# A change to a kernel

A Trainium2 kernel in Tile for eight cores. Each change is traced through the code before it is run; then its result is given, and at the end why.

## The inputs

From the reference program:

~~~python
D_MODEL = 1024
BATCH = 1
SEQ = 2048
DEPTH = 1
M_HEADS = 4
M_QK_DIM = 128
M_V_DIM = 256
M_QK_WIDTH = M_HEADS * M_QK_DIM
M_WIDTH = M_HEADS * M_V_DIM
G_HEADS = 8
G_QK_DIM = 128
G_V_DIM = 128
G_WIDTH = G_HEADS * G_V_DIM
CONV_WIDTH = 4
MIX_WIDTH = M_WIDTH + G_WIDTH
CHUNK = 64
EPS = 1e-6
IN_SPLITS = (M_QK_WIDTH, M_QK_WIDTH, M_WIDTH, M_WIDTH, M_WIDTH, M_HEADS, M_HEADS,
             3 * G_WIDTH, G_WIDTH, G_HEADS, G_HEADS)
IN_COLS = sum(IN_SPLITS)
kernel_name = "hymba_style_mlstm_gdn_hybrid"
_drawn_inputs = setup_float32
def setup_float32(seed: int = 0) -> dict:
    key = jax.random.key(0)
    ks = jax.random.split(key, 13)
    f32 = jnp.float32
    x = jax.random.normal(ks[0], (BATCH, SEQ, D_MODEL), f32)
    attn_norm = 1.0 + 0.02 * jax.random.normal(ks[1], (DEPTH, D_MODEL), f32)
    w_in = jax.random.normal(ks[2], (DEPTH, D_MODEL, IN_COLS), f32) * (D_MODEL ** -0.5)
    m_i_bias = 0.1 * jax.random.normal(ks[3], (DEPTH, M_HEADS), f32)
    m_f_bias = (jnp.linspace(3.0, 6.0, M_HEADS, dtype=f32)[None, :]
                + 0.1 * jax.random.normal(ks[4], (DEPTH, M_HEADS), f32))
    m_out_norm = 1.0 + 0.02 * jax.random.normal(ks[5], (DEPTH, M_WIDTH), f32)
    g_conv = jax.random.normal(ks[6], (DEPTH, CONV_WIDTH, 3 * G_WIDTH), f32) * (CONV_WIDTH ** -0.5)
    g_a_log = jnp.log(jax.random.uniform(ks[7], (DEPTH, G_HEADS), f32, 1.0, 16.0))
    dt = jnp.exp(jax.random.uniform(ks[8], (DEPTH, G_HEADS), f32, np.log(1e-3), np.log(1e-1)))
    g_dt_bias = dt + jnp.log(-jnp.expm1(-dt))
    g_out_norm = 1.0 + 0.02 * jax.random.normal(ks[9], (DEPTH, G_V_DIM), f32)
    w_out = jax.random.normal(ks[10], (DEPTH, MIX_WIDTH, D_MODEL), f32) * (MIX_WIDTH ** -0.5)
    final_norm = 1.0 + 0.02 * jax.random.normal(ks[11], (D_MODEL,), f32)
    return {"x": x, "attn_norm": attn_norm, "w_in": w_in, "m_i_bias": m_i_bias,
            "m_f_bias": m_f_bias, "m_out_norm": m_out_norm, "g_conv": g_conv,
            "g_a_log": g_a_log, "g_dt_bias": g_dt_bias, "g_out_norm": g_out_norm,
            "w_out": w_out, "final_norm": final_norm}
def setup_float32(seed=0):
    import zlib
    import numpy as np
    out = dict(_drawn_inputs(seed))
    spreads = {}
    factors = {'attn_norm': 3.353,
     'm_i_bias': 200.0,
     'm_out_norm': 135.992,
     'g_out_norm': 79.476,
     'final_norm': 22.525}
    for name, (base, spread) in spreads.items():
        noise = np.random.default_rng([zlib.crc32(name.encode()), seed]).standard_normal(out[name].shape)
        drawn = base * np.exp(spread * noise) if base else spread * noise
        out[name] = __import__('jax').numpy.asarray(drawn.astype(out[name].dtype))
    for name, factor in factors.items():
        out[name] = (out[name] * factor).astype(out[name].dtype)
    return out
def setup_inputs():
    return {k: jnp.asarray(v).astype(jnp.bfloat16) for k, v in setup_float32(0).items()}
~~~

## The kernel

This version passes the check below. Parts that the changes do not touch are left out, as marked.

~~~python
import math
from contextlib import ExitStack
import concourse.bass as bass
from concourse import mybir
from concourse.libnrt import PhysicalAddress, logical_to_physical_core_id
from concourse.replica_groups import get_dma_mask_from_physical
F32 = mybir.dt.float32
BF = mybir.dt.bfloat16
I32 = mybir.dt.int32
I16 = mybir.dt.int16
AF = mybir.ActivationFunctionType
OP = mybir.AluOpType
EPS = 1e-6
ALL = [list(range(8))]
LNC = -0.5 * math.log(128.0)
NEG = -1.0e9
def input_shard_spec():
    return {}
def kernel(tc, ins, outs):
    nc = tc.nc
    out = outs[0]
    ctx = ExitStack()
    V, A, G, T, SP = nc.vector, nc.scalar, nc.gpsimd, nc.tensor, nc.sync
    pid = nc.partition_id()
    h = pid // 2
    half = pid % 2
    with ExitStack() as ctx:
        cp = ctx.enter_context(tc.tile_pool(name="const", bufs=1))
        pp = ctx.enter_context(tc.tile_pool(name="psum", bufs=2, space=bass.MemoryType.PSUM))
        def C(shape, dt, name):
            return cp.tile(shape, dt, name=name)
        wp = ctx.enter_context(tc.tile_pool(name="work", bufs=2, reuse_waits="tile"))
        gctx = ExitStack()
        gp = gctx.enter_context(tc.tile_pool(name="grp", bufs=2, reuse_waits="tile"))
        wo = [C([128, 8, 1024], BF, f"wo{i}") for i in range(2)]
        def PS(shape, tag, dt=F32):
            return pp.tile(shape, dt, name=tag, tag=tag, bufs=dict(pp=3, sv=1, ek=2, rec=2)[tag])
        x = ins["x"][0]
        xv = x.rearrange("(j2 q r s) d -> q r j2 s d", j2=2, q=2, r=8)
        xs = [C([128, 1024], BF, f"xs{i}") for i in range(2)]
        nhalf = C([128, 4], F32, "nhalf")
        V.memset(nhalf[:], -0.5)
        dummy = C([128, 1], F32, "dummy")
        A.activation(dummy[:], nhalf[:, 0:1], AF.Square)
        gb = wo[1][:, 0, :]
        def load_x(eng, i, j2):
            eng.dma_start(out=xs[i][j2 * 64 : j2 * 64 + 64, :],
                          in_=xv[i, bass.ds(pid, 1), j2].rearrange("o s d -> (o s) d"))
        load_x(SP, 0, 0)
        load_x(A, 0, 1)
        SP.dma_start(out=gb, in_=ins["attn_norm"][0].partition_broadcast(128))
        load_x(A, 1, 1)
        load_x(SP, 1, 0)
        win = ins["w_in"][0].rearrange("(k p) c -> p k c", p=128)
        wgt = C([128, 8, 24], BF, "wgt")
        bia = C([128, 24], BF, "bia")
        V.memset(bia[:], 0.0)
        wG = C([128, 8, 512], BF, "wG")
        def load_wg(i):
            base = (5128, 4104, 6152, 7176)[i]
            return SP.dma_start(out=wG[:, :, i * 128 : (i + 1) * 128],
                                in_=win[:, :, bass.ds(pid * 128 + base, 128)])
        load_wg(0)
        SP.dma_start(out=wgt[:, :, 0:8], in_=win[:, :, 4096:4104])
        SP.dma_start(out=wgt[:, :, 8:24], in_=win[:, :, 8200:8216])
        gno = C([128, 1], BF, "gno")
        mno = C([128, 2], BF, "mno")
# ... lines 68 to 70 left out
        for b in range(3):
            SP.dma_start(out=cwT[:, b, :], in_=cwv[bass.ds(pid * 128, 128), b, :])
        SP.dma_start(out=alog[:], in_=ins["g_a_log"][0].partition_broadcast(128))
        SP.dma_start(out=bia[:, 16:24], in_=ins["g_dt_bias"][0].partition_broadcast(128))
        SP.dma_start(out=bia[:, 0:4], in_=ins["m_i_bias"][0].partition_broadcast(128))
        SP.dma_start(out=bia[:, 4:8], in_=ins["m_f_bias"][0].partition_broadcast(128))
        def early_loads():
            return [load_wg(1), load_wg(2)]
        wM = C([128, 8, 1024], BF, "wM")
        wov = ins["w_out"][0].rearrange("(k p) c -> p k c", p=128)
        def behind(trigger, loads):
            for ld in loads:
                tc.add_manual_dep(
                    ld.ins, trigger.ins.name,
                    mybir.DependencyInfo(mybir.DependencyClass.Sync, mybir.DependencyReason.DATA),
                    reason="weights needed later leave the DMA queues to the gather of x",
                )
        def later(ins, earlier):
            tc.add_manual_dep(
                ins.ins, earlier.ins.name,
                mybir.DependencyInfo(mybir.DependencyClass.NoSync, mybir.DependencyReason.SCHED_ONLY),
                reason="keep the queue of this engine free for more urgent work",
            )
        def late_loads():
            loads = [load_wg(3)]
            loads.append(SP.dma_start(out=gno[:], in_=ins["g_out_norm"].rearrange("o d -> d o")))
            loads.append(SP.dma_start(out=mno[:], in_=ins["m_out_norm"][0, bass.ds(h * 256, 256)].rearrange("(c p) -> p c", p=128)))
            for i, base in ((1, 512), (0, 0)):
                loads.append(SP.dma_start(out=wM[:, :, i * 128 : (i + 1) * 128],
                                          in_=win[:, :, bass.ds(h * 128 + base, 128)]))
            for i, base in enumerate((1024, 2048, 3072)):
                loads.append(SP.dma_start(out=wM[:, :, 256 + i * 256 : 512 + i * 256],
                                          in_=win[:, :, bass.ds(h * 256 + base, 256)]))
            for i in range(4):
                loads.append(SP.dma_start(out=wo[i // 2][:, (i % 2) * 4 : (i % 2) * 4 + 4, :],
                                          in_=wov[:, i * 4 : (i + 1) * 4, :]))
            return loads
        identb = C([128, 128], BF, "identb")
        G.memset(identb[:], 0.0)
        G.affine_select(out=identb[:], in_=identb[:], compare_op=OP.not_equal, fill=1.0, base=0,
                        pattern=[[-1, 128]], channel_multiplier=1)
        srcT = [wo[1][:, 4 + i, :].rearrange("p (k j s) -> p k j s", j=2, k=8) for i in range(2)]
        xnT = C([128, 4, 8, 8, 64], BF, "xnT")
        identf = C([128, 128], F32, "identf")
        V.tensor_copy(identf[:], identb[:])
# ... lines 116 to 120 left out
        par = C([128, 8], F32, "par")
        ji = C([128, 32], I32, "ji")
        hf = C([128, 1], F32, "hf")
        rm = C([128, 2], F32, "rm")
        G.iota(ji[:, 0:8], pattern=[[0, 4], [1, 2]], base=0, channel_multiplier=0)
        G.memset(rm[:], 0.0)
        G.affine_select(out=rm[:], in_=rm[:], compare_op=OP.is_ge, fill=1.0, base=63,
                        pattern=[[0, 2]], channel_multiplier=-1)
        V.tensor_copy(par[:], ji[:, 0:8])
        V.tensor_copy(hf[:], par[:, bass.ds(pid, 1)])
        V.tensor_tensor(rm[:, 0:1], rm[:, 0:1], hf[:], op=OP.is_equal)
# ... lines 132 to 140 left out
        SEL = C([128, 16, 128], BF, "SEL")
        pi = C([128, 32], I32, "pi")
        pf = C([128, 32], F32, "pf")
        jf = C([128, 32], F32, "jf")
# ... lines 145 to 158 left out
        diag = C([128, 3, 4, 128], BF, "diag")
        cwf = C([128, 3, 4], F32, "cwf")
        Npd = C([128, 8, 128], BF, "Npd")
        Td = C([128, 8, 128], BF, "Td")
        Zf = C([128, 8, 128], BF, "Zf")
# ... lines 164 to 192 left out
        def own_gates(i):
            V.tensor_copy(srcT[i][:, :, 1], tps[i][:, :, 1, :])
            for k in range(8):
                T.matmul(gog[:, i, :], lhsT=srcT[i][:, k].rearrange("p j s -> p (j s)"), rhs=wgt[:, k, :],
                         start=(i == 0 and k == 0), stop=(i == 1 and k == 7), skip_group_check=True)
        ssxs, xn_ = [], []
        warm = PS([128, 512], "pp")
        def warm_up():
            T.matmul(warm[:], lhsT=identb[:], rhs=xn_[0][:, 0:512], start=True, stop=True)
# ... lines 202 to 235 left out
        for j2 in range(2):
# ... lines 237 to 241 left out
        for c, (lo, w) in enumerate(((0, 0), (8, 0), (4, 1), (16, 0))):
# ... lines 243 to 248 left out
        with tc.collective(replica_groups=ALL, shared_outs=[xnT[:], grcv], sems=6, stream="x") as cc:
# ... lines 250 to 263 left out
            for i, snd in enumerate(sends):
                cc.wait_inc(cc.sems[i], incs[i], acquire=[grcv if snd is None else snd[0]])
        for t_ in (Npd, Td, Zf):
            last_setup = G.memset(t_[:], 0.0)
# ... lines 268 to 273 left out
        hpe = T.partition_id() % 2
        def xm(jj, k, lo, n):
            return xnF[:, bass.ds(hpe * 2 + jj, 1), k, lo : lo + n].rearrange("p o f -> p (o f)")
        coef = C([128, 2], F32, "coef")
# ... lines 278 to 296 left out
        Q = C([128, 5, 16], F32, "Q")
# ... lines 298 to 302 left out
        QH = C([128, 5, 8], F32, "QH")
# ... lines 304 to 314 left out
        RFB = C([128, 2, 128], BF, "RFB")
        RFm = C([128, 128], BF, "RFm")
        RFm2 = RFm[:].unsqueeze(1).to_broadcast([128, 2, 128])
        egq = C([128, 16], F32, "egq")
        def split3(src, i, n):
            V.tensor_copy(S3[:, i, 0:n], src)
            V.tensor_tensor(X32[:, 0:n], src, S3[:, i, 0:n], op=OP.subtract)
            V.tensor_copy(S3[:, i, 32 : 32 + n], X32[:, 0:n])
            V.tensor_tensor(S3[:, i, 64 : 64 + n], X32[:, 0:n], S3[:, i, 32 : 32 + n], op=OP.subtract)
            rps = PS([128, 128], "ek", BF)
            T.transpose(rps[:], S3[:, i, :], identb[:])
            return rps
        logs = []
        def gate_math():
            yield 0, 6000
            gr2 = grcv.rearrange("p (a b) f -> p b a f", b=2)
            V.tensor_tensor(gr2[:, 0], gr2[:, 0], gr2[:, 1], op=OP.add)
            gr3 = gr2[:, 0].rearrange("p a (j c) -> p a j c", c=4)
            pre4 = pre[:].rearrange("p c (j a) -> p c a j", a=4)
            for c in range(4):
                V.tensor_scalar(pre4[:, c], gr3[:, :, :, c], b4[:, c : c + 1], None, op0=OP.add)
            V.scalar_tensor_tensor(ab[:], z2, -1.0, z2, op0=OP.mult, op1=OP.max)
            later(A.activation(ab[:], ab[:], AF.Exp, scale=-1.0), tanh_ins[0])
            A.activation(ab[:], ab[:], AF.Ln, bias=1.0)
            V.scalar_tensor_tensor(ab[:], z2, 0.0, ab[:], op0=OP.max, op1=OP.add)
            logs.append(V.tensor_tensor(L2[:], ab[:], coef[:].unsqueeze(2).to_broadcast([128, 2, 16]), op=OP.mult))
            later(A.activation(beta[:], pre[:, 1, :], AF.Tanh, scale=0.5), tanh_ins[0])
            yield 0, 4000
            cps = PS([128, 2, 32], "ek")
# ... lines 344 to 349 left out
            V.tensor_scalar(RFB[:, 0, :], rps[:], -1.0, None, op0=OP.mult)
            V.tensor_scalar(beta[:], beta[:], 1.0, 0.5, op0=OP.add, op1=OP.mult)
            V.tensor_scalar(nga[:], gcol, -1.0, LNC, op0=OP.mult, op1=OP.add)
            A.activation(eg2[:], cs[:, :, 16:32], AF.Exp)
            V.tensor_tensor(kex[:], gl, gcol, op=OP.subtract)
# ... lines 355 to 357 left out
        def stab_math():
            V.tensor_tensor_scan(inc[:], one16[:], cs[:, 1, 0:16], 0.0, op0=OP.mult, op1=OP.add)
            V.tensor_tensor(Q[:, 2, :], inc[:], cs[:, 1, 0:16], op=OP.subtract)
            V.tensor_tensor(Q[:, 2, :], Q[:, 2, :], cs[:, 0, 0:16], op=OP.add)
            V.tensor_tensor(Q[:, 0, :], pre[:, 0, :], Q[:, 2, :], op=OP.subtract)
            yield 0, 1200
# ... lines 364 to 379 left out
            A.activation(wsd[:], wsd[:], AF.Exp)
            V.tensor_scalar(emt[:], Mh, -1.0, None, op0=OP.mult)
            yield 100, 2500
            rps = split3(emt[:], 1, 8)
            A.copy(RFm[:], rps[:])
            A.activation(fin[:], Mph, AF.Exp, scale=-1.0, bias=QH[:, 3, 0:1])
            V.tensor_tensor(emt[:], emt[:], Bh, op=OP.subtract)
            V.tensor_scalar(emt[:], emt[:], 41.0, None, op0=OP.min)
            A.activation(emt[:], emt[:], AF.Exp, scale=2.0, bias=lneps[:])
            V.tensor_scalar(ub[:], uh, LNC, None, op0=OP.add)
            V.tensor_scalar(mpb[:], Mph, LNC, None, op0=OP.add)
            yield 100, 0
        def tri_consts():
            later(V.tensor_scalar(pi[:], pi[:], 31, None, op0=OP.bitwise_and), logs[0])
            V.tensor_copy(pf[:], pi[:])
            V.tensor_copy(jf[:], ji[:])
            V.tensor_tensor(low[:], pf[:], jf[:], op=OP.is_gt)
            V.tensor_tensor(up[:], pf[:], jf[:], op=OP.is_lt)
            V.tensor_tensor(Ic[:], pf[:], jf[:], op=OP.is_equal)
            V.tensor_tensor(pi[:], pi[:], ji[:], op=OP.bitwise_xor)
            V.tensor_copy(pf[:], pi[:])
            for l in range(6):
                V.tensor_scalar(ge[:, l, :], pf[:], float(2**l), None, op0=OP.is_ge)
            V.tensor_tensor(ge[:, 0:5, :], ge[:, 0:5, :], ge[:, 1:6, :], op=OP.subtract)
            V.tensor_tensor(m0[:], ge[:, 0, :], low[:], op=OP.mult)
            for l in range(1, 5):
                V.tensor_tensor(mU[:, l, :], ge[:, l, :], up[:], op=OP.mult)
            yield 0, 0
        cb = [C([128, 516], BF, f"cb{b}") for b in range(3)]
        S32 = [C([128, 128], F32, f"S32_{i}") for i in range(2)]
        Sb = [C([128, 128], BF, f"Sb_{i}") for i in range(2)]
# ... lines 411 to 415 left out
        def gdn_kqv(g):
            kqT = gp.tile([128, 4, 2, 128], BF, name="kqT", bufs=4)
            vT = gp.tile([128, 4, 128], BF, name="vT", bufs=4)
            sqs = []
            def proj(b):
                ps = PS([128, 512], "pp")
                for k in range(8):
                    T.matmul(ps[:], lhsT=wG[:, k, b * 128 : (b + 1) * 128],
                             rhs=xnF[:, g, k, :], start=(k == 0), stop=(k == 7))
                    if k == 3:
                        yield 1050, 0
                if g == 0:
                    V.memset(cb[b][:, 0:3], 0.0)
                else:
                    V.tensor_copy(cb[b][:, 0:3], cb[b][:, 512:515])
                A.copy(cb[b][:, 3:515], ps[:])
                yield 1050, 0
            def conv(b):
                p2 = PS([128, 512], "pp")
                for t in range(4):
                    T.matmul(p2[:], lhsT=diag[:, b, t, :], rhs=cb[b][:, t : t + 512],
                             start=(t == 0), stop=(t == 3))
                th = wp.tile([128, 512], BF, name="th")
                tanh_ins.append(A.activation(th[:], p2[:], AF.Tanh, scale=0.5))
                dst = kqT[:, :, b, :] if b < 2 else vT[:]
                st[g]["silu"] = V.scalar_tensor_tensor(dst, th[:].rearrange("p (c f) -> p c f", c=4), 1.0,
                                       p2[:].rearrange("p (c f) -> p c f", c=4), op0=OP.add, op1=OP.mult)
                if b < 2:
                    sq = wp.tile([128, 4, 128], BF, name="sq", tag="sq", bufs=2)
                    G.tensor_tensor(sq[:], kqT[:, :, b, :], kqT[:, :, b, :], op=OP.mult)
                    sqs.append(sq)
            def norm2(b, ssq):
                for c in range(4):
                    T.matmul(ssq[:, c : c + 1], lhsT=sqs[b][:, c, :], rhs=onec[:], start=True, stop=True)
            yield from proj(0)
            yield from proj(1)
            conv(0)
            yield 1050, 0
            yield from proj(2)
            conv(1)
            yield 1050, 0
            conv(2)
            ssq = PS([128, 4], "rec")
            norm2(0, ssq)
            rk = gp.tile([128, 4], F32, name="rk", bufs=4)
            V.tensor_scalar(rk[:], ssq[:], 4 * EPS, None, op0=OP.add)
            G.tensor_tensor(rk[:], rk[:], nhalf[:], op=OP.pow)
            yield 1050, 0
            st[g].update(kqT=kqT, vT=vT, rk=rk, norm=norm2)
        def gdn_norm(g):
            yield 0, 2000
            ssq = PS([128, 4], "rec")
            st[g]["norm"](1, ssq)
            eq = gp.tile([128, 4], F32, name="eq", bufs=4)
            V.tensor_scalar(eq[:], ssq[:], 4 * EPS, EPS, op0=OP.add, op1=OP.mult)
            st[g].update(eq=eq)
            yield 100, 0
        def gdn_z(g):
            zt = gp.tile([128, 4, 128], BF, name="zt", bufs=4)
            zp = PS([128, 4, 128], "pp")
            for c in range(4):
                for k in range(8):
                    T.matmul(zp[:, c, :], lhsT=xnF[:, g, k, c * 128 : (c + 1) * 128],
                             rhs=wG[:, k, 384:512], start=(c == 0 and k == 0), stop=(c == 3 and k == 7),
                             skip_group_check=True)
                yield 540, 0
            th = wp.tile([128, 4, 128], BF, name="thz", tag="th")
            A.activation(th[:], zp[:], AF.Tanh, scale=0.5)
            V.scalar_tensor_tensor(zt[:], th[:], 1.0, zp[:], op0=OP.add, op1=OP.mult)
            st[g]["zt"] = zt
            yield 0, 0
        sup = [{} for _ in range(2)]
        def blocks(t, b):
            return t[32 * b : 32 * b + 32, :, 32 * b : 32 * b + 32]
        def bc8(m):
            return m.unsqueeze(1).to_broadcast([m.shape[0], 8, 32])
        def gdn_pre(g):
            kqT, vT, rk = st[g]["kqT"], st[g]["vT"], st[g]["rk"]
            u = sup[g // 2]
            if g % 2 == 0:
                u["Np"] = gp.tile([128, 8, 128], BF, name="Np", bufs=2)
            Np = u["Np"]
            o = 4 * (g % 2)
            sc = gp.tile([128, 4, 4], F32, name="sc", bufs=4)
            sc0 = V.tensor_tensor(sc[:, 0, :], beta[:, g * 4 : g * 4 + 4], rk[:], op=OP.mult)
            later(sc0, st[g]["silu"])
            V.tensor_scalar(sc[:, 1, :], sc[:, 0, :], 0.5, None, op0=OP.mult)
            V.scalar_tensor_tensor(sc[:, 2, :], sc[:, 0, :], -1.0, rk[:], op0=OP.mult, op1=OP.mult)
            V.tensor_tensor(sc[:, 3, :], sc[:, 2, :], eg[:, g * 4 : g * 4 + 4], op=OP.mult)
            AT = gp.tile([128, 4, 128], BF, name="AT", bufs=4)
            for c in range(4):
                cc = g * 4 + c
                E = PS([128, 512], "ek")
# ... lines 509 to 513 left out
                EN = wp.tile([128, 128], BF, name="EN")
                EA = wp.tile([128, 128], BF, name="EA")
# ... lines 516 to 522 left out
        def gdn_rows(g):
            kqT, vT, sc, u, o = st[g]["kqT"], st[g]["vT"], st[g]["sc"], sup[g // 2], 4 * (g % 2)
            if g % 2 == 0:
                u["kan"] = gp.tile([128, 8, 128], BF, name="kan", bufs=1)
# ... lines 527 to 530 left out
            EW = wp.tile([128, 4, 128], BF, name="EW", tag="th")
# ... lines 532 to 537 left out
            ke = gp.tile([128, 4, 128], BF, name="ke", bufs=4)
            vb = gp.tile([128, 4, 128], BF, name="vb", bufs=4)
            def bc(a):
                return a.unsqueeze(2).to_broadcast([128, 4, 128])
# ... lines 542 to 546 left out
        def gdn_solve(s_):
            u = sup[s_]
            Np = u["Np"]
            Ra = u["Ra"] = gp.tile([128, 8, 128], BF, name="Ra")
# ... lines 551 to 554 left out
            Tc = gp.tile([128, 8, 32], BF, name="Tc", bufs=1)
            Rc = gp.tile([128, 8, 32], BF, name="Rc", bufs=1)
            Zc = gp.tile([128, 8, 32], BF, name="Zc", bufs=1)
# ... lines 558 to 561 left out
            V.tensor_tensor(Tc[:], Tc[:], bc8(Ic[:]), op=OP.add)
            def expand(dst, src):
                for b in range(4):
                    (G if b % 2 else V).tensor_copy(blocks(dst, b), src[32 * b : 32 * b + 32])
# ... lines 566 to 604 left out
            Z6 = gp.tile([128, 8, 64], BF, name="Z6", bufs=1)
# ... lines 606 to 615 left out
            for i in range(2):
# ... lines 617 to 620 left out
                WTn = gp.tile([128, 4, 128], BF, name="WTn", bufs=3)
# ... lines 622 to 624 left out
        def gdn_rec(g):
            t = st[g]
            y = gp.tile([128, 4, 128], BF, name="y", bufs=1)
            for c in range(4):
# ... lines 629 to 633 left out
                vnb = wp.tile([128, 128], BF, name="vnb")
# ... lines 635 to 643 left out
                ss = wp.tile([128, 1], F32, name="ss")
                jk = wp.tile([128, 128], BF, name="jk", bufs=1)
                A.activation(jk[:], o[:], AF.Square, scale=1.0 / math.sqrt(128.0), accum_out=ss[:])
                t1 = wp.tile([128, 1], F32, name="t1")
# ... lines 648 to 655 left out
            yT = gp.tile([128, 4, 128], BF, name="yT", bufs=1)
            V.tensor_scalar(yT[:], yp[:], gsc[:], None, op0=OP.mult)
            dst = dG[:, g % 2, :, g // 2, :]
            with tc.collective(replica_groups=ALL, shared_outs=[dst], sems=1, stream="g") as cc_:
# ... lines 660 to 662 left out
                )
                cc_.wait_inc(cc_.sems[0], inc_, acquire=[dst])
            yield 260, 0
        mqk = C([128, 2, 1024], BF, "mqk")
# ... lines 667 to 677 left out
        def m_state():
            for c in range(8):
# ... lines 680 to 685 left out
                qk = wp.tile([128, 256], BF, name="qk")
# ... lines 687 to 696 left out
                T.matmul(kv[:], lhsT=ksr[:, c, :], rhs=v1[:, c, 0:257], start=True, stop=True)
                later(G.tensor_copy(Cb[:, c, :], C32[c % 2][:]), last_setup)
                V.scalar_tensor_tensor(C32[(c + 1) % 2][:], C32[c % 2][:], dcy[:, c : c + 1], kv[:],
                                       op0=OP.mult, op1=OP.add)
                yield 270, 0
            V.tensor_copy(csend[:], C32[0][:])
            with tc.collective(replica_groups=ALL, shared_outs=[cex], sems=1, stream="m") as cc_:
                inc_ = cc_.remote_dma_broadcast_einops(cex, csend[:], remote_sem=cc_.sems[0],
                                                       repeat="R p f -> S p R f")
                cc_.wait_inc(cc_.sems[0], inc_, acquire=[cex])
            yield 0, 0
        def cfix(c):
            return V.scalar_tensor_tensor(Cb[:, c, :], cin[:], fin[:, c : c + 1], Cb[:, c, :], op0=OP.mult, op1=OP.add)
        def m_cin():
            yield 0, 4000
            V.tensor_scalar(cin[:], cex[:, bass.ds(h * 2, 1), :].rearrange("p o f -> p (o f)"), hf[:], None,
                            op0=OP.mult)
            cfix(0)
            cfix(1)
            yield 0, 800
        gates_ = {}
        def m_gate(c):
# ... lines 719 to 721 left out
            E = PS([128, 384], "ek")
# ... lines 723 to 726 left out
            EP = wp.tile([128, 128], BF, name="EP")
            W = wp.tile([128, 128], BF, name="W")
# ... lines 729 to 734 left out
            for k in range(8):
                T.matmul(oz[:], lhsT=xm(jj, k, m * 128, 128),
                         rhs=wM[:, k, 512:1024], start=(k == 0), stop=(k == 7))
                if k == 3:
                    yield 1050, 0
            th = wp.tile([128, 512], BF, name="thm", tag="th")
            A.activation(th[:], oz[:], AF.Tanh, scale=0.5)
            zt = wp.tile([128, 256], BF, name="ztm")
            V.scalar_tensor_tensor(zt[:], th[:, 256:512], 1.0, oz[:, 256:512], op0=OP.add, op1=OP.mult)
            gate = wp.tile([128, 256], BF, name="gate", bufs=8)
            V.scalar_tensor_tensor(gate[:], th[:, 0:256], 1.0, zt[:], op0=OP.add, op1=OP.mult)
            gates_[c] = gate
            yield 1050, 0
        def m_fin(c):
# ... lines 749 to 753 left out
            qT, P, gate = mqk[:, 0, c * 128 : (c + 1) * 128], mqk[:, 1, c * 128 : (c + 1) * 128], gates_[c]
            num = PS([128, 257], "rec" if t_r[3].done else "ek")
            T.matmul(num[:], lhsT=P, rhs=v1[:, c, 0:257], start=True, stop=False)
            T.matmul(num[:], lhsT=qT, rhs=Cb[:, c, :], start=False, stop=True)
            ss = wp.tile([128, 1], F32, name="ssm")
            jk = wp.tile([128, 256], BF, name="jkm", bufs=1)
            A.activation(jk[:], num[:, 0:256], AF.Square, scale=1.0 / 16.0, accum_out=ss[:])
            d = wp.tile([128, 2], F32, name="dm")
            A.activation(d[:, 0:1], num[:, 256:257], AF.Square, scale=math.sqrt(EPS))
            G.tensor_scalar(ss[:], d[:, 0:1], emt[:, c : c + 1], ss[:], op0=OP.max, op1=OP.add)
            G.tensor_tensor(ss[:], ss[:], nhalf[:, 0:1], op=OP.pow)
            ym = wp.tile([128, 256], BF, name="ym")
            V.scalar_tensor_tensor(ym[:], num[:, 0:256], ss[:], gate[:], op0=OP.mult, op1=OP.mult)
            yield 260, 2600
            yp = PS([128, 2, 128], "sv", BF)
            for b in range(2):
                T.transpose(yp[:, b, :], ym[:, b * 128 : (b + 1) * 128], identb[:])
            for b in range(2):
                A.activation(yTm[jj][:, b, m * 128 : (m + 1) * 128], yp[:, b, :], AF.Copy, scale=msc[:, b : b + 1])
            yield 130, 0
        def m_send(p):
            dst = dM[:, p]
            with tc.collective(replica_groups=ALL, shared_outs=[dst], sems=1, stream="m") as cc_:
                inc_ = cc_.remote_dma_broadcast_einops(
                    dst, yTm[p][:, :, :], remote_sem=cc_.sems[0],
                    rearrange="R p c (S f) -> S p c R f",
                )
                cc_.wait_inc(cc_.sems[0], inc_, acquire=[dst])
            yield 0, 0
        outv = out[0].rearrange("(j r s) d -> j s r d", j=4, r=8)
        zzs, zfs, obs, fnb = [], [], [], []
        flat = "p a f -> p (a f)"
        spots = [wG[:].rearrange(flat)[:, r * 1024 : (r + 1) * 1024] for r in range(4)]
        spots += [Td[:].rearrange(flat), Npd[:].rearrange(flat), Zf[:].rearrange(flat),
                  diag[:].rearrange("p b t f -> p (b t f)")[:, 0:1024]]
        land = [spots, [wM[:, r, :] for r in range(8)]]
        whole = [[wG[:], Td[:], Npd[:], Zf[:], diag[:]], [wM[:]]]
        def late_pool():
            gctx.close()
            lp = ctx.enter_context(tc.tile_pool(name="late", bufs=1, reuse_waits="tile"))
            fnb.append(lp.tile([128, 1024], BF, name="fnb"))
            SP.dma_start(out=fnb[0][:], in_=ins["final_norm"][:].partition_broadcast(128))
            for p in range(2):
                zzs.append(lp.tile([128, 1024], F32, name=f"zz{p}"))
                zfs.append(lp.tile([128, 1024], F32, name=f"zf{p}"))
                obs.append(lp.tile([128, 1024], BF, name=f"ob{p}"))
            return
            yield
        acc = {}
        last_mm = [None]
        segs = ((0, 448), (448, 896), (896, 1024))
        def out_g(p):
            acc[p] = [PS([128, hi - lo], ("rec", "rec", "ek")[i] if p else "pp") for i, (lo, hi) in enumerate(segs)]
            for n, (lo, hi) in enumerate(segs):
                for r in range(8):
                    mm = T.matmul(acc[p][n][:], lhsT=dG[:, p, r].rearrange("p j s -> p (j s)"),
                             rhs=wo[1][:, r, lo:hi], start=(r == 0), stop=False)
                    if p == 1:
                        later(mm, last_mm[0])
                yield (hi - lo) * 4, 0
        def out_proj(p):
            zz, ob, zf = zzs[p], obs[p], zfs[p]
            ss = wp.tile([128, 3], F32, name="sso")
            rs = wp.tile([128, 1], F32, name="rso")
            for i, (lo, hi) in enumerate(segs):
                cols = slice(lo, hi)
                ps = acc[p][i][:]
                for k in range(8):
                    hh, c = divmod(k, 2)
                    mm = T.matmul(ps, lhsT=dM[:, p, c, 2 * hh : 2 * hh + 2].rearrange("p r s -> p (r s)"),
                             rhs=wo[0][:, k, cols], start=False, stop=(k == 7))
                last_mm[0] = mm
                V.tensor_tensor(zz[:, cols], ps, xs[p][:, cols], op=OP.add)
                A.activation(ob[:, cols], zz[:, cols], AF.Square, scale=1.0 / 32.0, accum_out=ss[:, i : i + 1])
                if i == 1:
                    G.tensor_scalar(rs[:], ss[:, 0:1], ss[:, 1:2], EPS, op0=OP.add, op1=OP.add)
                if i != 1:
                    gain = slice(0 if i == 0 else segs[1][0], hi)
                    V.tensor_tensor(zf[:, gain], zz[:, gain], fnb[0][:, gain], op=OP.mult)
                yield (hi - lo) * 4, 0
            G.tensor_tensor(rs[:], rs[:], ss[:, 2:3], op=OP.add)
            G.tensor_tensor(rs[:], rs[:], nhalf[:, 0:1], op=OP.pow)
            V.tensor_scalar(ob[:, 0:640], zf[:, 0:640], rs[:], None, op0=OP.mult)
            A.activation(ob[:, 640:1024], zf[:, 640:1024], AF.Copy, scale=rs[:])
            to_rank0(p, ob)
            halves = [(slice(j2 * 64, (j2 + 1) * 64), outv[p + 2 * j2]) for j2 in range(2)]
            for rows, dst in halves:
                SP.dma_start(out=dst[:, 0, :], in_=ob[rows])
            for rows, dst in halves:
                if p == 1:
                    SP.dma_start(out=dst[:, 1:8, :], in_=wM[rows, 1:8, :])
                    continue
                SP.dma_start(out=dst[:, 1:4, :],
                             in_=wG[rows].rearrange("p a f -> p (a f)")[:, 1024:4096].rearrange("p (r d) -> p r d", r=3))
                for r in range(4, 8):
                    SP.dma_start(out=dst[:, r, :], in_=spots[r][rows])
            yield 0, 0
        def to_rank0(p, ob):
            with tc.collective(replica_groups=ALL, shared_outs=whole[p], sems=1, stream=f"o{p}") as cc_:
                for arm in tc.SwitchCoreId([mybir.EngineType.Pool]):
                    rank = arm.logical % 8
                    first = arm.logical - rank
                    node = arm.pa.node_id if hasattr(arm.pa, "node_id") else arm.node_id_4
                    phys0 = logical_to_physical_core_id(first, arm.node_id_4)
                    pa0 = PhysicalAddress.from_phys(phys0, node_id=arm.node_id_4)
                    if rank > 0:
                        cc_.remote_dma(
                            land[p][rank], ob[:], remote_sem=cc_.sems[0],
                            pid=pa0.pnc, routing_id=pa0.rid,
                            dma_engine_mask=get_dma_mask_from_physical(int(arm) % 128, phys0),
                        )
                    else:
                        cc_.wait_entry_barrier(synchronizes=whole[p])
                        total = 0
                        for r in range(1, 8):
                            src = logical_to_physical_core_id(first + r, arm.node_id_4)
                            total += bin(get_dma_mask_from_physical(src, phys0)).count("1")
                        cc_.wait_inc(cc_.sems[0], total, acquire=whole[p])
        def chain(*gens):
            for g_ in gens:
                yield from g_() if callable(g_) else g_
        class Task:
            def __init__(self, gen, after=()):
                self.gen, self.after, self.ready, self.done = gen, after, 0.0, False
        t_g = Task(gate_math())
        t_b = Task(stab_math(), [t_g])
        t_c = Task(tri_consts(), [t_g])
        t_p = [Task(gdn_kqv(g)) for g in range(4)]
        t_n = [Task(gdn_norm(g), [t_p[g]]) for g in range(4)]
        t_z = [Task(gdn_z(g), [t_p[g]]) for g in range(4)]
        t_e = [Task(gdn_pre(g), [t_n[g], t_g]) for g in range(4)]
        t_w = [Task(gdn_rows(g), [t_e[g]]) for g in range(4)]
        t_s = [Task(gdn_solve(s_), t_e[2 * s_ : 2 * s_ + 2]) for s_ in range(2)]
        t_r = [Task(gdn_rec(g), [t_s[g // 2], t_z[g]]) for g in range(4)]
        for g in range(1, 4):
            t_p[g].after = [t_p[g - 1]]
            t_e[g].after.append(t_e[g - 1])
            t_w[g].after.append(t_w[g - 1])
            t_r[g].after.append(t_r[g - 1])
        t_w[2].after.append(t_s[0])
        t_s[0].after.append(t_c)
        t_m = Task(m_state(), [t_b, t_p[3]])
        def m_gates():
            for c in range(8):
                while not mq_done[c]:
                    yield 0, 500
                yield from m_gate(c)
        t_mg = Task(m_gates(), [t_b, t_p[3]])
        t_x = Task(m_cin(), [t_m])
        t_f = [Task(m_fin(c), [t_x]) for c in range(8)]
        for c in range(2, 8):
            t_f[c].after.append(t_f[c - 2])
        t_h = [Task(m_send(p), t_f[4 * p : 4 * p + 4]) for p in range(2)]
        t_h[1].after.append(t_h[0])
        def arrival(ns):
            yield 0, ns
        t_l = Task(late_pool(), [t_r[3]])
        t_a = [Task(arrival(4000), [t_h[0]]), Task(arrival(6000), [t_h[1]]),
               Task(arrival(6000), [t_r[2]]), Task(arrival(6000), [t_r[3]])]
        t_og = [Task(out_g(0), [t_l, t_a[2], t_mg]), Task(out_g(1), [t_l, t_a[3], t_mg, t_f[6], t_f[7]])]
        t_o = [Task(out_proj(0), [t_a[0], t_og[0]]), Task(out_proj(1), [t_a[1], t_og[1]])]
        t_o[1].after.append(t_o[0])
        t_og[1].after.append(t_o[0])
        order = [*t_n, t_r[0], t_r[1], t_r[2], t_r[3], t_s[0], t_s[1], *t_e, t_g, t_b, t_c, t_p[0], t_p[1], t_w[0], t_w[1], t_p[2], t_w[2], t_w[3], t_p[3],
                 t_z[0], t_z[1], t_m, t_x, *t_h, *t_f, t_z[2], t_z[3], t_mg, t_l, *t_a, *t_o, *t_og]
        weave = tc.manual_schedule(engines={mybir.EngineType.PE})
        weave.__enter__()
        now = 0.0
        while order:
            able = [t for t in order if all(a.done for a in t.after)]
            pick = next((t for t in able if t.ready <= now), None)
            if pick is None:
                pick = min(able, key=lambda t: t.ready)
                now = pick.ready
            step = next(pick.gen, None)
            if step is None:
                pick.done = True
                order.remove(pick)
            else:
                now += step[0]
                if weave and not t_m.done and now > 24000:
                    weave.__exit__(None, None, None)
                    weave = None
                pick.ready = now + step[1]
~~~

## The check

Each version is built for the chip and then run in the instruction-level simulator with its race detector on. The run must end, and the outputs must be finite and agree with the reference within bounds. A version can fail by a data race, a semaphore race, a deadlock, NaN or inf, wrong values, a read of memory that it has not written, or a refusal by the build. The simulator fills memory that was never written with NaN and refuses most reads of bytes that still belong to an earlier tile. Tile gives a tile its slot at its first write; tiles of one tag take their slots in the order in which the code first writes them, while other ready work may be reordered; a deadlock over slots is found when the kernel is built. The race detector takes semaphore waits and drains, with what follows from them, as order. Queue order serves between TensorE's matmuls and transposes, except in the row-tile case below; on another engine it does not order a compute instruction's write after an earlier compute instruction's read, whatever the distance. It also counts as data races, when nothing orders them, two engines on one PSUM bank and 32-partition quadrant, reads included; two matmuls from different row tiles of one tiling mode into one bank and quadrant; and two Pool instructions in which different Q7 cores both read or both write the same 16 partitions, the cores being counted from each operand's start partition. A wait on an engine's compute instruction covers its earlier compute instructions. Most reads of SBUF or PSUM bytes last written under another tensor's name are refused, padding included.

## Change 1, to the kernel above

~~~diff
--- before.py
+++ after.py
@@ -38,7 +38,7 @@
         x = ins["x"][0]
         xv = x.rearrange("(j2 q r s) d -> q r j2 s d", j2=2, q=2, r=8)
         xs = [C([128, 1024], BF, f"xs{i}") for i in range(2)]
-        nhalf = C([128, 4], F32, "nhalf")
+        nhalf = C([128, 8], F32, "nhalf")
         V.memset(nhalf[:], -0.5)
         dummy = C([128, 1], F32, "dummy")
         A.activation(dummy[:], nhalf[:, 0:1], AF.Square)
@@ -392,7 +392,7 @@
         def tri_consts():
             later(V.tensor_scalar(pi[:], pi[:], 31, None, op0=OP.bitwise_and), logs[0])
             V.tensor_copy(pf[:], pi[:])
-            V.tensor_copy(jf[:], ji[:])
+            later(V.tensor_copy(jf[:], ji[:]), logs[0])
             V.tensor_tensor(low[:], pf[:], jf[:], op=OP.is_gt)
             V.tensor_tensor(up[:], pf[:], jf[:], op=OP.is_lt)
             V.tensor_tensor(Ic[:], pf[:], jf[:], op=OP.is_equal)
@@ -459,7 +459,7 @@
             norm2(0, ssq)
             rk = gp.tile([128, 4], F32, name="rk", bufs=4)
             V.tensor_scalar(rk[:], ssq[:], 4 * EPS, None, op0=OP.add)
-            G.tensor_tensor(rk[:], rk[:], nhalf[:], op=OP.pow)
+            G.tensor_tensor(rk[:], rk[:], nhalf[:, 0:4], op=OP.pow)
             yield 1050, 0
             st[g].update(kqT=kqT, vT=vT, rk=rk, norm=norm2)
         def gdn_norm(g):
@@ -781,28 +781,29 @@
                 cc_.wait_inc(cc_.sems[0], inc_, acquire=[dst])
             yield 0, 0
         outv = out[0].rearrange("(j r s) d -> j s r d", j=4, r=8)
-        zzs, zfs, obs, fnb = [], [], [], []
-        flat = "p a f -> p (a f)"
-        spots = [wG[:].rearrange(flat)[:, r * 1024 : (r + 1) * 1024] for r in range(4)]
-        spots += [Td[:].rearrange(flat), Npd[:].rearrange(flat), Zf[:].rearrange(flat),
-                  diag[:].rearrange("p b t f -> p (b t f)")[:, 0:1024]]
-        land = [spots, [wM[:, r, :] for r in range(8)]]
-        whole = [[wG[:], Td[:], Npd[:], Zf[:], diag[:]], [wM[:]]]
+        zzs, obs, fnb, jko = [], [], [], []
+        ROW = 1032
+        flat = [wM[:].rearrange("p k c -> p (k c)"), xnT[:].rearrange("p j k r s -> p (j k r s)")]
+        whole = [wM[:], xnT[:]]
+        land = [f[:, 0 : 7 * ROW].rearrange("p (r f) -> p r f", r=7) for f in flat]
+        sums = [f[:, 0 : 7 * ROW].bitcast(F32).rearrange("p (r f) -> p r f", r=7)[:, :, 512:515] for f in flat]
         def late_pool():
             gctx.close()
             lp = ctx.enter_context(tc.tile_pool(name="late", bufs=1, reuse_waits="tile"))
             fnb.append(lp.tile([128, 1024], BF, name="fnb"))
             SP.dma_start(out=fnb[0][:], in_=ins["final_norm"][:].partition_broadcast(128))
+            jko.append(lp.tile([128, 448], BF, name="jko"))
             for p in range(2):
                 zzs.append(lp.tile([128, 1024], F32, name=f"zz{p}"))
-                zfs.append(lp.tile([128, 1024], F32, name=f"zf{p}"))
-                obs.append(lp.tile([128, 1024], BF, name=f"ob{p}"))
+                obs.append(lp.tile([128, ROW], BF, name=f"ob{p}"))
             return
             yield
         acc = {}
         last_mm = [None]
         segs = ((0, 448), (448, 896), (896, 1024))
         def out_g(p):
+            G.memset(land[p][:, :, 1024:ROW], 0.0)
+            G.memset(obs[p][:, 1024:ROW], 0.0)
             acc[p] = [PS([128, hi - lo], ("rec", "rec", "ek")[i] if p else "pp") for i, (lo, hi) in enumerate(segs)]
             for n, (lo, hi) in enumerate(segs):
                 for r in range(8):
@@ -812,9 +813,8 @@
                         later(mm, last_mm[0])
                 yield (hi - lo) * 4, 0
         def out_proj(p):
-            zz, ob, zf = zzs[p], obs[p], zfs[p]
-            ss = wp.tile([128, 3], F32, name="sso")
-            rs = wp.tile([128, 1], F32, name="rso")
+            zz, ob = zzs[p], obs[p]
+            ss = ob[:, 1024:1030].bitcast(F32)
             for i, (lo, hi) in enumerate(segs):
                 cols = slice(lo, hi)
                 ps = acc[p][i][:]
@@ -824,32 +824,40 @@
                              rhs=wo[0][:, k, cols], start=False, stop=(k == 7))
                 last_mm[0] = mm
                 V.tensor_tensor(zz[:, cols], ps, xs[p][:, cols], op=OP.add)
-                A.activation(ob[:, cols], zz[:, cols], AF.Square, scale=1.0 / 32.0, accum_out=ss[:, i : i + 1])
-                if i == 1:
-                    G.tensor_scalar(rs[:], ss[:, 0:1], ss[:, 1:2], EPS, op0=OP.add, op1=OP.add)
-                if i != 1:
-                    gain = slice(0 if i == 0 else segs[1][0], hi)
-                    V.tensor_tensor(zf[:, gain], zz[:, gain], fnb[0][:, gain], op=OP.mult)
+                jk = jko[0]
+                A.activation(jk[:, 0 : hi - lo], zz[:, cols], AF.Square, scale=1.0 / 32.0, accum_out=ss[:, i : i + 1])
+                V.tensor_tensor(ob[:, cols], zz[:, cols], fnb[0][:, cols], op=OP.mult)
                 yield (hi - lo) * 4, 0
-            G.tensor_tensor(rs[:], rs[:], ss[:, 2:3], op=OP.add)
-            G.tensor_tensor(rs[:], rs[:], nhalf[:, 0:1], op=OP.pow)
-            V.tensor_scalar(ob[:, 0:640], zf[:, 0:640], rs[:], None, op0=OP.mult)
-            A.activation(ob[:, 640:1024], zf[:, 640:1024], AF.Copy, scale=rs[:])
             to_rank0(p, ob)
-            halves = [(slice(j2 * 64, (j2 + 1) * 64), outv[p + 2 * j2]) for j2 in range(2)]
-            for rows, dst in halves:
-                SP.dma_start(out=dst[:, 0, :], in_=ob[rows])
-            for rows, dst in halves:
-                if p == 1:
-                    SP.dma_start(out=dst[:, 1:8, :], in_=wM[rows, 1:8, :])
-                    continue
-                SP.dma_start(out=dst[:, 1:4, :],
-                             in_=wG[rows].rearrange("p a f -> p (a f)")[:, 1024:4096].rearrange("p (r d) -> p r d", r=3))
-                for r in range(4, 8):
-                    SP.dma_start(out=dst[:, r, :], in_=spots[r][rows])
+            yield 0, 0
+        def out_write(p):
+            ob = obs[p]
+            ss = ob[:, 1024:1030].bitcast(F32)
+            rs = wp.tile([128, 8], F32, name="rso")
+            V.tensor_tensor(rs[:, 0:7], sums[p][:, :, 0], sums[p][:, :, 1], op=OP.add)
+            V.scalar_tensor_tensor(rs[:, 0:7], rs[:, 0:7], EPS, sums[p][:, :, 2], op0=OP.add, op1=OP.add)
+            V.tensor_tensor(rs[:, 7:8], ss[:, 0:1], ss[:, 1:2], op=OP.add)
+            V.scalar_tensor_tensor(rs[:, 7:8], rs[:, 7:8], EPS, ss[:, 2:3], op0=OP.add, op1=OP.add)
+            G.tensor_tensor(rs[:], rs[:], nhalf[:], op=OP.pow)
+            def scale(r, on_act):
+                t = land[p][:, r, 0:1024] if r < 7 else ob[:, 0:1024]
+                if on_act:
+                    A.activation(t, t, AF.Copy, scale=rs[:, r : r + 1])
+                else:
+                    V.tensor_scalar(t, t, rs[:, r : r + 1], None, op0=OP.mult)
+            for lo, hi in ((0, 2), (2, 4), (4, 7), (7, 8)):
+                for r in range(lo, hi):
+                    scale(r, r in (3, 6))
+                for j2 in range(2):
+                    rows = slice(j2 * 64, (j2 + 1) * 64)
+                    dst = outv[p + 2 * j2]
+                    if lo == 7:
+                        SP.dma_start(out=dst[:, 0, :], in_=ob[rows, 0:1024])
+                    else:
+                        SP.dma_start(out=dst[:, lo + 1 : hi + 1, :], in_=land[p][rows, lo:hi, 0:1024])
             yield 0, 0
         def to_rank0(p, ob):
-            with tc.collective(replica_groups=ALL, shared_outs=whole[p], sems=1, stream=f"o{p}") as cc_:
+            with tc.collective(replica_groups=ALL, shared_outs=[whole[p]], sems=1, stream=f"o{p}") as cc_:
                 for arm in tc.SwitchCoreId([mybir.EngineType.Pool]):
                     rank = arm.logical % 8
                     first = arm.logical - rank
@@ -857,18 +865,19 @@
                     phys0 = logical_to_physical_core_id(first, arm.node_id_4)
                     pa0 = PhysicalAddress.from_phys(phys0, node_id=arm.node_id_4)
                     if rank > 0:
-                        cc_.remote_dma(
-                            land[p][rank], ob[:], remote_sem=cc_.sems[0],
-                            pid=pa0.pnc, routing_id=pa0.rid,
-                            dma_engine_mask=get_dma_mask_from_physical(int(arm) % 128, phys0),
-                        )
+                        for lo, hi in (segs[0], segs[1], (segs[2][0], ROW)):
+                            cc_.remote_dma(
+                                land[p][:, rank - 1, lo:hi].bitcast(F32), ob[:, lo:hi].bitcast(F32), remote_sem=cc_.sems[0],
+                                pid=pa0.pnc, routing_id=pa0.rid,
+                                dma_engine_mask=get_dma_mask_from_physical(int(arm) % 128, phys0),
+                            )
                     else:
-                        cc_.wait_entry_barrier(synchronizes=whole[p])
+                        cc_.wait_entry_barrier(synchronizes=[whole[p]])
                         total = 0
                         for r in range(1, 8):
                             src = logical_to_physical_core_id(first + r, arm.node_id_4)
-                            total += bin(get_dma_mask_from_physical(src, phys0)).count("1")
-                        cc_.wait_inc(cc_.sems[0], total, acquire=whole[p])
+                            total += 3 * bin(get_dma_mask_from_physical(src, phys0)).count("1")
+                        cc_.wait_inc(cc_.sems[0], total, acquire=[whole[p]])
         def chain(*gens):
             for g_ in gens:
                 yield from g_() if callable(g_) else g_
@@ -914,8 +923,9 @@
         t_o = [Task(out_proj(0), [t_a[0], t_og[0]]), Task(out_proj(1), [t_a[1], t_og[1]])]
         t_o[1].after.append(t_o[0])
         t_og[1].after.append(t_o[0])
+        t_ow = [Task(out_write(0), [t_o[0]]), Task(out_write(1), [t_o[1]])]
         order = [*t_n, t_r[0], t_r[1], t_r[2], t_r[3], t_s[0], t_s[1], *t_e, t_g, t_b, t_c, t_p[0], t_p[1], t_w[0], t_w[1], t_p[2], t_w[2], t_w[3], t_p[3],
-                 t_z[0], t_z[1], t_m, t_x, *t_h, *t_f, t_z[2], t_z[3], t_mg, t_l, *t_a, *t_o, *t_og]
+                 t_z[0], t_z[1], t_m, t_x, *t_h, *t_f, t_z[2], t_z[3], t_mg, t_l, *t_a, *t_o, *t_og, *t_ow]
         weave = tc.manual_schedule(engines={mybir.EngineType.PE})
         weave.__enter__()
         now = 0.0
~~~

### Trace

1. Hunks, in the diff's order.
- `nhalf` grows from 4 to 8 F32 columns; the `rk` power takes `nhalf[:, 0:4]`.
- `jf` copy gains a `later` edge to `logs[0]`.
- Landing moves from `wG/Td/Npd/Zf/diag` and `wM` to `wM` (p=0) and `xnT` (p=1), in rows of `ROW = 1032`. `sums` views three F32 per row.
- `late_pool` drops `zf`, adds `jko`, and widens `ob` by 8 columns.
- `out_g` adds two Pool memsets.
- `out_proj` puts the squares' sums into `ob[:, 1024:1030]` and sends unnormalised rows.
- New `out_write` normalises all eight row groups and stores them.
- `to_rank0` sends three F32 pieces per sender and waits for three times the count.
- `t_ow` tasks are added.

2. Constants. `V.memset(nhalf[:], -0.5)` fills all 8 columns. Readers take `0:1`, `0:4` and, in `out_write`, all 8 against `rs` [128, 8]: shapes agree. `tri_consts` starts only when `t_g` is done, so `logs[0]` exists. Both ends of the new edge are VectorE instructions, and `logs[0]` does not depend on `jf` in any printed line. No cycle is introduced.

3. Geometry. `wM` holds 8*1024 = 8192 columns; 7*1032 = 7224 fit. `xnT` holds 4*8*8*64 = 16384. Row r starts at byte 2064r, a multiple of 4. As F32 the row is 516 long, and 1024 bf16 = F32 index 512, so `512:515` is bf16 1024..1029, exactly `ss`. First row: columns 0..1031; middle row 3: 3096..4127; last row 6: 6192..7223. Sent pieces are 0:448, 448:896 and 896:1032; all bounds are even, giving 224, 224 and 68 F32. Source and target shapes agree, and `rank - 1` runs 0..6.

4. Does `ob` contain unwritten bytes when sent? `out_g` clears 1024:1032; the three segments write 0:1024; the activations write sums 0, 1 and 2 into 1024:1030; 1030:1032 stay zero. `out_proj(p)` follows `t_og[p]`, and `out_g` follows `t_l`, so `obs[p]` exists. `jk` is 448 wide and segments are 448, 448, 128. The accumulator output is F32 by bitcast. All bytes are written under `ob`'s own name.

5. Is a live weight or activation destroyed by the pad memsets? `land[0][:, :, 1024:1032]` overwrites parts of `wM`. Printed reads of `wM` are in `m_gate`, and `out_g(0)` waits for `t_mg`, whose loop covers c = 0..7. The `mqk` projection is not printed in full, but `m_gates` holds each c until `mq_done[c]`, so its columns 0..7 are finished by then. For p=1, `xnT` is read as `xnF` by `gdn_kqv`, `gdn_z` and `xm`. `out_g(1)` waits for `t_a[3]`, hence `t_r[3]`, which waits for its predecessors and each `t_z`; `t_mg` covers `xm`. All these readers are traced earlier, so Tile orders the memsets after them.

6. Can a sender overwrite rank 0's region too early? `shared_outs=[whole[p]]` declares the full tile, and rank 0 calls `wait_entry_barrier(synchronizes=[whole[p]])`. Local accesses of `wM` or `xnT`, the memset included, precede the collective in the trace. The declared tile is the one actually landed in, and p=0 and p=1 use different tiles. The old landing tiles are no longer touched, so removing them from `whole` loses nothing.

7. Semaphore count. Each sender issues three DMAs with the same mask. With a mask of n bits the old count was n per sender; now it is 3n, and `total += 3 * bin(...).count("1")` sums seven senders. For example, n = 16 would give 336. The Trainium skill's DMA page warns that a partial count on a shared semaphore says nothing about which data landed; here the one wait takes the full total, which no subset of increments can reach. `stream=f"o{p}"` and separate collectives keep p=0 and p=1 apart.

8. On ranks above 0, what does `out_write` read? No data lands there. The pads of `land[p]` are zero from the memset, so `rs[:, 0:7]` = EPS^-0.5 = 1000. The payload is old weights or normalised x, finite, and 1000 times that is within bf16. No NaN arises there. Are the payload bytes fully written? `wM`'s loads cover 0:128, 128:256 and three pieces of 256 from 256, which is all 1024 of each k. `xnT` is filled by the gather.

9. Does the new in-place write of `ob` overtake the send? Before, `ob` was only read after `to_rank0`. Now `scale(7, False)` writes `ob[:, 0:1024]` while a sender's DMAs may still be reading. `cc_.remote_dma(..., ob[...])` is traced before it with `ob` as a source, so Tile has a write-after-read dependency to express, as it does for any DMA source. How the builder attaches completion in a `SwitchCoreId` arm is not printed. The similar pattern is `yT` with `bufs=1`, whose slot is rewritten each g after a send, though that send's source lies in omitted lines. Nothing printed breaks the dependency; it remains the riskiest point.

10. Rank 0's arithmetic. `rs[:, 0:7]` = s0+s1, then (+EPS)+s2; column 7 is the same from its own `ss`. Squares carry 1/32 scale, so the sum is the mean over 1024. The power -0.5 follows on Pool, all SBUF. `scale` applies rs column r to row r (rank r+1), and column 7 to `ob`. Stores: 0:2 go to dst 1:3, 2:4 to 3:5, 4:7 to 5:8, and `ob` to 0. Every output row is written once. The gain is applied before the normaliser, costing one extra bf16 rounding, which is small. Rows r = 3 and 6 go to ScalarE, the others to VectorE, with a per-partition F32 scalar.

11. Ordering in `out_write`: `wait_inc(..., acquire=[whole[p]])` is the writer that `sums` and `land` reads follow; each store follows the scaling of its rows. `rs` is a `wp` tile with both column ranges written before the power. Pool instructions take dependent waits from Tile. No PSUM is touched, and PE order is unchanged.

12. Could the new tasks deadlock? `out_write(0)` waits on o0's arrivals. Senders need only the entry barrier and their own `out_proj(0)`; those do not need rank 0's `out_write`. Rank 0's Pool also waited within o0 before. Late-pool space shrinks: two 4096-byte `zf` go, against 896 bytes of `jko` and 32 of `ob`.

13. Weighing: layout, counts, initial writes and barriers all close. The riskiest new access is the in-place scaling of `ob` beside the remote send, closed by the traced source operand `ob[:, lo:hi]`; landing in `xnT` is closed by the task edges and the entry barrier. The forecast is a pass.

Verdict before the run: it passes the check (chance of passing: 77 in 100).

### Result

The version passed the check.

## Why change 1 passed

A near version produced NaN or inf:

~~~text
concourse.bass_interp.WorkerFailure: Worker process crashed during simulation: 2 (exit code 1), 6 (exit code 1), 8 (exit code 1)
Worker 2 raised bass_rust.NonfiniteError: ob0_2489 has 2 nan elements, 0.011488970588235293%
(The other workers' errors are in this exception's `raised`, and on stderr.)
~~~

From that version to this one:

~~~diff
--- before.py
+++ after.py
@@ -868,5 +868,5 @@
                         for lo, hi in (segs[0], segs[1], (segs[2][0], ROW)):
                             cc_.remote_dma(
-                                land[p][:, rank - 1, lo:hi], ob[:, lo:hi], remote_sem=cc_.sems[0],
+                                land[p][:, rank - 1, lo:hi].bitcast(F32), ob[:, lo:hi].bitcast(F32), remote_sem=cc_.sems[0],
                                 pid=pa0.pnc, routing_id=pa0.rid,
                                 dma_engine_mask=get_dma_mask_from_physical(int(arm) % 128, phys0),
~~~

The easiest place to break is the row that carries two number formats. `ss = ob[:, 1024:1030].bitcast(F32)` puts three F32 sums into a bf16 tile, and the third piece, `(segs[2][0], ROW)`, sends columns 896 to 1031 together. The line that keeps it right is `ob[:, lo:hi].bitcast(F32)`, with the same view on the landing side.

Read as bf16, the low half of an F32 sum is an arbitrary 16-bit pattern, and some patterns have all exponent bits set, which is NaN, or inf where the fraction bits are zero. Read as F32, each sum is itself. Each pair of bf16 payload values takes sign and exponent from its upper member, so it is finite when the payload is. Columns 1030 and 1031 are zeroed by `G.memset(obs[p][:, 1024:ROW], 0.0)`. All piece bounds are even, so the view is legal.

The near version's message fits: 2 elements at 0.011488970588235293% means 17408 elements, which is 128 partitions times 136 columns, exactly the third piece of `ob0`. The message does not print the two columns, but they are low halves of sums: the payload columns reach the output, which is finite in the run that passed, the pad is zero, and the upper half of a finite F32 sum is finite as bf16.

The deciding rule is read from the message's count: 136 elements per partition are bf16 columns, where the F32 view has 68, so the simulator checks a transfer's elements in the dtype of its access. A same-dtype copy moves the same bytes either way; no run on a chip is shown.

The trace in hindsight. One remark proves false: step 12 has rank 0's Pool waiting for the arrivals within o0. By default `cc_.wait_inc` only declares the count and holds no engine, and this core's later accesses to the buffers in `acquire=` wait for it. The result does not turn on this. The deciding facts are in step 3, which works out that the sums sit at bf16 columns 1024 to 1029 and that the pieces become 224, 224 and 68 F32, and in step 4, which shows every sent byte written. Neither asks what the view is for: read as bf16, the sums can be NaN. Step 13 names the in-place scaling of `ob` as the riskiest access instead, so the real protection goes unnamed. The pass settles step 9's doubt in the simulator. Step 5 rests on left-out lines for `mqk` and `mq_done`.

To carry over. When F32 values are packed into a bf16 tile and sent with it, check the dtype of every access to those bytes, the transfer included: a bf16 view of an F32 half can be NaN to the simulator although no arithmetic is wrong.
